# A change to a kernel

A Trainium2 kernel in raw Bass. Each change is traced through the code before it is run; then its result is given, and at the end why.

## The inputs

From the reference program:

~~~python
D_MODEL = 1024
BATCH = 1
SEQ = 512
DEPTH = 1
GRID_W = 64
PLE_DIM = 256
ATT_HEADS = 8
ATT_KV_HEADS = 2
HEAD_DIM = 128
Q_BLOCK = 128
ROPE_THETA = 10000.0
DN_HEADS = 8
DN_DK = 128
DN_DV = 128
CONV_K = 5
CHUNK = 64
EPS = 1e-6
ATT_W = ATT_HEADS * HEAD_DIM
KV_W = ATT_KV_HEADS * HEAD_DIM
DN_KW = DN_HEADS * DN_DK
DN_VW = DN_HEADS * DN_DV
IN_SIZES = (ATT_W, KV_W, KV_W, ATT_W,
            DN_KW, DN_KW, DN_VW, 2 * DN_HEADS, 2 * DN_HEADS, DN_VW,
            D_MODEL, D_MODEL)
IN_W = ATT_W + 2 * KV_W + ATT_W + 2 * DN_KW + DN_VW + 4 * DN_HEADS + DN_VW + 2 * D_MODEL
CTX_LEN = 256
GLA_HEADS = 4
GLA_DK = 64
GLA_DV = 128
GLA_WIDTH = GLA_HEADS * GLA_DV
GATE_RANK = 16
GATE_NORMALIZER = 16.0
POOL_WINDOWS = (2, 4, 8, 16)
POOL_GROUP = 128
POOL_WIDTH = POOL_GROUP * len(POOL_WINDOWS)
MIX_WIDTH = GLA_WIDTH + POOL_WIDTH
Q_COLS = GLA_HEADS * GLA_DK
K_COLS = GLA_HEADS * GLA_DK
V_COLS = GLA_WIDTH
G_COLS = GLA_WIDTH
A_COLS = 2 * GATE_RANK
OFF_K = Q_COLS
def setup_inputs(seed=0):
    out = dict(first_inputs(seed))
    for name, value in second_inputs(seed + 1).items():
        if name != "x":
            out[name + "_2"] = value
    return out
def setup_inputs(seed=0):
    import zlib
    import numpy as np
    out = dict(_drawn_inputs(seed))
    spreads = {}
    factors = {'q_norm': 7.639,
     'k_norm': 8.0,
     'ple_norm': 3.0,
     'norm1_g_2': 3.633,
     'b_decay_2': 3.991,
     'gla_norm_g_2': 23.201,
     'pool_scale_2': 15.747,
     'dn_norm': 5.037,
     'norm_post': 3.817,
     'norm2_g_2': 8.0}
    for name, (base, spread) in spreads.items():
        noise = np.random.default_rng([zlib.crc32(name.encode()), seed]).standard_normal(out[name].shape)
        drawn = base * np.exp(spread * noise) if base else spread * noise
        out[name] = __import__('jax').numpy.asarray(drawn.astype(out[name].dtype))
    for name, factor in factors.items():
        out[name] = (out[name] * factor).astype(out[name].dtype)
    return out
~~~

## The kernel

This version passes the check below. Parts that the changes do not touch are left out, as marked.

~~~python
from contextlib import ExitStack
import numpy as np
import concourse.bass as bass
from concourse import mybir
F32 = mybir.dt.float32
U32 = mybir.dt.uint32
ALU = mybir.AluOpType
ACT = mybir.ActivationFunctionType
AXX = mybir.AxisListType.X
P = 128
SEQ, DM = 512, 1024
NT = SEQ // P
KC = DM // P
EPS = 1e-6
HD = 128
NH, NKV = 8, 2
# ... lines 17 to 21 left out
NTC = CTX // P
CH2 = 64
H2, DK2, DV2 = 4, 64, 128
# ... lines 25 to 35 left out
CK = 64
NCK = SEQ // CK
C_ID, C_ONE = 0, 128
# ... lines 39 to 41 left out
C_BLE = C_DG + CK
C_BGE, C_BGT, C_BLT = C_BLE + P, C_BLE + 2 * P, C_BLE + 3 * P
C_EPS = C_BLE + 4 * P
# ... lines 45 to 48 left out
C_SEL = C_REV + EPG
C_N = C_SEL + 32
V_PRE, V_DN, V_N1, V_N2, V_GLA, V_PS, V_BADA, V_C, V_CC = 0, 8, 9, 17, 25, 26, 30, 78, 86
V_N = 94
# ... lines 53 to 99 left out
class Lane:
    def __init__(self, eng, chain):
        self.eng, self.chain = eng, chain
        self.raised, self.followed = {}, {}
        self.i, self.per, self.at = None, {}, None
    def value(self, table, sem):
        n = table[sem]
        if self.i is None or not self.per.get((id(table), sem), 0):
            return n
        return self.i * self.per[(id(table), sem)] + n
    def did(self, ins, sem=None, also=()):
        sem = self.chain if sem is None else sem
        ins.then_inc(sem, 1)
        self.raised[sem] = self.raised.get(sem, 0) + 1
# ... lines 114 to 122 stand in the diff
    def need(self, sem, n=1):
        self.followed[sem] = self.followed.get(sem, 0) + n
        self.eng.wait_ge(sem, self.value(self.followed, sem))
    def enter(self, i, raised, followed):
        self.i = i
        self.per = {}
        for s, n in raised.items():
            self.raised.setdefault(s, 0)
            self.per[(id(self.raised), s)] = n
# ... lines 132 to 134 left out
        self.at = (dict(self.raised), dict(self.followed))
    def leave(self, turns):
        for table, before in ((self.raised, self.at[0]), (self.followed, self.at[1])):
            for s in table:
                per = self.per.get((id(table), s), 0)
                assert table[s] - before.get(s, 0) == per, (s, table[s] - before.get(s, 0), per)
                table[s] = before.get(s, 0) + turns * per
        self.i, self.per = None, {}
def build(nc, a, out, dumps):
    ctx = ExitStack()
    with ctx:
        def sb(name, *shape):
            return ctx.enter_context(nc.sbuf_tensor(name, [P, *shape], F32))
        def sem(name):
            return ctx.enter_context(nc.semaphore(name))
        const = sb("const", C_N)
        ident = const[:, C_ID:C_ID + P]
        ones = const[:, C_ONE:C_ONE + P]
# ... lines 153 to 156 left out
        blk = [const[:, C_BLE:C_BLE + P], const[:, C_BGE:C_BGE + P]]
        blk_rest = [const[:, C_BGT:C_BGT + P], const[:, C_BLT:C_BLT + P]]
        eps = const[:, C_EPS:C_EPS + 1]
        eps128 = const[:, C_EPS + 1:C_EPS + 2]
        one = const[:, C_EPS + 2:C_EPS + 3]
        fold = const[:, C_SEL:C_SEL + 32]
        wslot01 = sb("wslot01", 2, KC * WC)
        cols = sb("cols", V_N)
# ... lines 165 to 181 left out
        top = [0]
        def at(off, *shape):
            n = int(np.prod(shape))
            assert off + n <= ARENA, (off, n)
            top[0] = off + n
            v = arena[:, off:off + n]
            if len(shape) == 1:
                return v
            names = "abcde"[:len(shape)]
            return v.rearrange(f"p ({' '.join(names)}) -> p {' '.join(names)}",
                               **{k: s for k, s in zip(names[1:], shape[1:])})
        K = 256
        hT = at(0, KC, SEQ)
        mixT = at(16 * K, KC, SEQ)
        B = 32 * K
# ... lines 197 to 228 left out
        top[0] = D + 16 * K
# ... lines 230 to 246 left out
        assert top[0] <= 32 * K
# ... lines 248 to 251 left out
        assert top[0] <= D + 16 * K
# ... lines 253 to 270 left out
        g2T = at(B + 8 * K, H2, SEQ)
        catT = at(B + 16 * K, KC, SEQ)
        k2 = at(B + 48 * K, NT + NTC, 256)
        v2 = at(top[0], NT + NTC, 512)
# ... lines 275 to 277 left out
        bdec = at(top[0], 512)
        wpool = at(top[0], len(WINDOWS), P)
        gtrow = at(top[0], DM)
        la_at = top[0]
        la = at(top[0], NT + NTC, 512)
        G = top[0]
        pm = at(G, 2, NT, SEQ)
        pmT = at(top[0], 2, SEQ)
# ... lines 286 to 291 stand in the diff
        swork = at(top[0], 2, 2, 2, P)
        qb = at(0, 2, 2, SEQ)
        kb = at(8 * K, 2, 2, SEQ)
        sprev = at(16 * K, 2, 2, 8, P)
        wo23 = [at(la_at, KC, WC), at(kst_at, KC, WC)]
# ... lines 297 to 302 stand in the diff
        yacc = x3n
        h3T = h2T
        rowf = at(B + 16 * K, DM)
        rowg = at(B + 20 * K, DM)
        xg = at(16 * K, 2, DM)
        lg = at(16 * K, NT, 4 + NE)
        rgrp = at(top[0], 3, NT, NG)
        rexp = at(top[0], NT, NE)
# ... lines 311 to 322 left out
        assert top[0] <= 24 * K
# ... lines 324 to 348 left out
        assert top[0] <= after_ygat
        top[0] = after_ygat
# ... lines 351 to 362 left out
        pss = ctx.enter_context(nc.psum_tensor("pss", [P, 4, 512], F32))
# ... lines 364 to 374 left out
        s = {n: sem(n) for n in names}
        for n in """mix_kept kk_ready bx_ready be_ready bn_ready bsub_ready rhs_ready ex_ready e_ready cc_ready z_ready
                tte_ready tt_ready vb_ready r_ready vn_ready kdec_ready st_ready o_ready at_pre at_ready sum_ready qs_ready tap_ready rk_in rk_out bt_ready""".split():
            s[n] = sem(n)
        for k in range(4):
            s["ld_w", k] = sem(f"ld_w{k}")
        for k in range(2):
            s["ld_pm", k] = sem(f"ld_pm{k}")
            s["ld_win", k] = sem(f"ld_win{k}")
            s["ld_wout", k] = sem(f"ld_wout{k}")
            s["ygat_ready", k] = sem(f"ygat_ready{k}")
# ... lines 386 to 422 left out
        for key, col, n in (("k2", O2_K, 256), (("v2", 0), O2_V, 256), (("v2", 1), O2_V + 256, 256), ("q2", O2_Q, 256),
# ... lines 424 to 429 left out
        slot_of, before, turn_of, last = [], [], [], {}
        for end, many in slot_group:
            start = len(slot_of)
            for n in range(start, end):
                k = (n - start) % many
                slot_of.append(k)
                before.append(last.get(k, (-1, 0))[0])
                turn_of.append(last.get(k, (-1, 0))[1] + 1)
# ... lines 438 to 450 left out
        for i in range(NH * NT + 2):
# ... lines 452 to 454 left out
                steps.append(("turn", i - 2))
                if (i - 2) % NT == NT - 1:
                    steps.append(("head", (i - 2) // NT))
            if i in (2, 11, 16, 25):
                steps.append(("ada_rows", i))
            if i in (4, 13, 18, 27):
                steps.append(("ada_turn", i))
            if i in (6, 8, 20, 22):
# ... lines 463 to 469 stand in the diff
            return V_CONV + j + (j >= 2) + (j > 12) + (j > 18)
        def step_of(n):
            return (0, n) if n < NCK // 2 else (1, NCK - 1 - n)
        def chunk(q, x):
            c = NCK - 1 - q if x else q
            return slice(c * CK, (c + 1) * CK)
        HX = [slice(0, CK), slice(CK, P)]
        def off_block(g, x):
            lower = x == g
            i, j = (32, 0) if lower else (0, 32)
            return slice(x * CK + i, x * CK + i + 32), slice(x * CK + j, x * CK + j + 32), j, i
        def coef(v, g, q, h, n=1):
            c = g * 32 + q * 8 + h
            return v[:, c:c + n]
        def tap(j, k):
            c = k * 24 + ((j + 8) % 16 if j < 16 else j)
            return ccols[:, c:c + 1]
        def spread(v, n=P):
            return v.unsqueeze(2).broadcast_to([P, v.shape[1], n])
        def over(v, m):
# ... lines 490 to 495 stand in the diff
                c = (3 if n < 4 else 7) - c
            return (NT if n < 4 else 0) + c // 2, c % 2
        def chunk_col(d, n):
            t, u = chunk_at(d, n)
            return 2 * t + u
        def state_at(d, m2, n):
            if n < 4:
                return swork[:, n % 2, d, m2, :]
            if n == 12:
                return None
            t, u = chunk_at(d, n)
            return sprev[:, d, m2, 2 * t + u, :]
        def scale_rows(eng, L, V, g):
            for x in range(2):
                o = inv_N[HX[x], g, :, :]
                b = inv_b[HX[x], g, :]
                rows_ = b.unsqueeze(2).broadcast_to([CK, 32, 32]) if x == g else b.unsqueeze(1).broadcast_to([CK, 32, 32])
                L.did(V.tensor_tensor(o, o, rows_, ALU.mult))
# ... lines 514 to 517 left out
        def eliminate(L, V, g, j):
            m, w = 31 - j, j + 1
            t = inv_p[g][:, 0:m * w].rearrange("p (i c) -> p i c", c=w)
            L.did(V.tensor_tensor(t, inv_N[:, g, j + 1:32, j:j + 1].broadcast_to([P, m, w]),
                                  inv_X[:, g, j:j + 1, 0:w].broadcast_to([P, m, w]), ALU.mult))
# ... lines 523 to 526 left out
        def _(sp):
            issued = [0]
            def load(dst, src, name):
                sp.dma_start(dst, src).then_inc(s[name], 16)
            def stream_to(key):
                while True:
                    n = issued[0]
                    k, src, _, _ = weights[n]
                    if before[n] >= 0:
                        sp.wait_ge(s["w_used"], before[n] + 1)
                    sp.dma_start(slot_view(n), src).then_inc(s["ld_w", slot_of[n]], 16)
# ... lines 538 to 544 left out
            def rows(dst, row, src, n):
                sp.dma_start(dst[row:row + n, :], src.rearrange("(r n) -> r n", n=P)).then_inc(s["ld_vecs"], 16)
# ... lines 547 to 647 left out
        def _(pe):
            L = Lane(pe, None)
            jobs = {"v": 0, "s": 0}
            banks = {"v": psv, "s": pss}
            at_slot = [0]
            mm, tr = nc.tensor.matmul, nc.tensor.transpose
            def bank(r):
                n = jobs[r]
                if n >= 4:
                    pe.wait_ge(s["free_" + r], n - 3)
                jobs[r] += 1
                return banks[r][:, n % 4, :]
# ... lines 660 to 693 left out
            def turn_chunks(v):
# ... lines 695 to 698 left out
                m.then_inc(s["full_s"], 1)
# ... lines 700 to 703 left out
            def ada_rows():
                w = slot(("ada", ada[0]))
                strips(bank("s"), csilu, w, WC).then_inc(s["full_s"], 1)
                used()
                ada[0] += 1
            def ada_turn():
# ... lines 710 to 714 left out
                m.then_inc(s["full_s"], 1)
# ... lines 716 to 732 left out
            strips(bank("s"), w, hT, SEQ).then_inc(s["full_s"], 1)
            used()
            for t in range(NT):
                if t == 1:
# ... lines 737 to 741 left out
                    m.then_inc(s["full_v"], 1)
# ... lines 743 to 757 left out
            for what, i in steps:
                h, t = divmod(i, NT)
                if what == "scores":
                    mm(bank("s"), qkT[:, h, t * P:(t + 1) * P], qkT[:, NH + h // (NH // NKV), :], start=True,
                       stop=True).then_inc(s["full_s"], 1)
# ... lines 763 to 769 left out
                elif what == "head":
                    L.need(s["pT_ready"], NT)
                    kv = 1280 + (i // (NH // NKV)) * HD
                    product(bank("s"), [(atok[:, k, kv:kv + HD], pT[:, i % 2, k, :]) for k in range(NT)])\
                        .then_inc(s["full_s"], 1)
# ... lines 775 to 792 left out
            def grow(n):
                pe.wait_ge(s["rhs_ready"], n + 1)
                mm(bank("v"), same, dRG[:, n % 2, :, :].rearrange("p h f -> p (h f)"), start=True, stop=True)\
                    .then_inc(s["full_v"], 1)
            def key_query(n):
                g, q = step_of(n)
                o = bank("v")
                for h in range(NH):
                    for x in range(2):
                        ck = chunk(q, x)
                        m = mm(o[HX[x], h * CK:(h + 1) * CK], kT[:, h, ck], qT[:, h, ck], start=True, stop=True)
                m.then_inc(s["full_v"], 1)
            def off_first(n):
# ... lines 806 to 814 left out
                m.then_inc(s["full_s"], 1)
            def off_second(n):
# ... lines 817 to 823 left out
                m.then_inc(s["full_s"], 1)
# ... lines 825 to 832 left out
            def new_values(n, hg):
# ... lines 834 to 843 left out
                m.then_inc(s["full_s"], 1)
            def key_values(n, hg):
# ... lines 846 to 851 left out
                for x in range(2):
                    m[x].then_inc(s["full_v"], 1)
            def intra(n, hg):
# ... lines 855 to 861 left out
                m.then_inc(s["full_v"], 1)
            for j in range(24 + 2):
                if j == 2:
# ... lines 865 to 872 left out
                    m.then_inc(s["full_v"], 1)
# ... lines 874 to 881 left out
                if 0 <= i < 16:
# ... lines 883 to 887 left out
                    m.then_inc(s["full_s"], 1)
# ... lines 889 to 891 left out
                if j in KK_AT:
                    pe.wait_ge(s["silu_ready"], NH)
                    for q in KK_AT[j]:
                        o = bank("s")
                        for h in range(NH):
                            for x in range(2):
                                ck = chunk(q, x)
                                m = mm(o[HX[x], h * CK:(h + 1) * CK], kT[:, h, ck], kT[:, h, ck], start=True, stop=True)
                        m.then_inc(s["full_s"], 1)
# ... lines 901 to 1023 left out
            for src, n in ((h2T, SEQ), (hcT, CTX)):
                strips(bank("v"), w, src, n).then_inc(s["full_v"], 1)
            used()
            for b in range(2):
# ... lines 1028 to 1031 left out
                if b == 0:
                    pe.wait_ge(s["ld_small"], 16 * 10)
                    L.need(s["a2_ready"], 2)
                    for t in range(NT + NTC):
                        mm(bank("v"), a2T[:, t * P:(t + 1) * P], wdec, start=True, stop=True)\
                            .then_inc(s["full_v"], 1)
            L.need(s["p2_ready"], 2 * NT)
            for g in range(4 + 1):
                if g < 4:
                    pe.wait_ge(s["ld_pm", g % 2], 16 * (g // 2 + 1))
                    o = bank("v")
                    product(o, [(p2[:, k, g * P:(g + 1) * P], pm[:, g % 2, k, :]) for k in range(NT)])\
                        .then_inc(s["full_v"], 1)
                    pe.drain().then_inc(s["pool_used"], 1)
                if g >= 1:
                    L.need(s["mT_ready"])
                    o = bank("s")
                    mm(o, wpool[:, g - 1, :], pmT[:, (g - 1) % 2, :], start=True, stop=True)\
                        .then_inc(s["full_s"], 1)
            phase(5)
            L.need(s["la_ready"], NT + NTC)
            for d in range(2):
                for m2 in range(2):
                    col = d * 256 + m2 * P
                    o = bank("s")
                    for t in range(NT):
                        m = mm(o[:, t * P:(t + 1) * P], la[:, t, col:col + P], blk[d], start=True, stop=True)
                    m.then_inc(s["full_s"], 1)
                    o = bank("s")
                    for t in range(NTC):
                        m = mm(o[:, t * P:(t + 1) * P], la[:, NT + t, col:col + P], blk[d], start=True, stop=True)
                    m.then_inc(s["full_s"], 1)
            for t in range(NT + NTC):
                o = bank("s")
                for d in range(2):
                    m = mm(o[:, d * 256:(d + 1) * 256], blk_rest[d], la[:, t, d * 256:(d + 1) * 256],
                           start=True, stop=True)
                m.then_inc(s["full_s"], 1)
            L.need(s["kst_ready"], NT + NTC)
            L.need(s["k2_ready"])
            for n in range(12):
# ... lines 1073 to 1093 stand in the diff
                    m = mm(o[:, c * P:(c + 1) * P], mod[:, 16 + c0 + c, 0:1].broadcast_to([P, P]), ident,
                           start=True, stop=True)
# ... lines 1096 to 1119 stand in the diff
            def logits(t):
                L.need(s["h3_ready"])
                L.need(s["half_ready"])
                token_tile("v", wrt, t, h3T, 0, NG + NE)
# ... lines 1124 to 1133 stand in the diff
                    m = mm(first[b][:, 0:WC], catT[:, c, 0:P], wo2[b][:, c, :], start=False, stop=(c == 3))
                m.then_inc(s["full_v"], 1)
            for t in range(1, NT):
                for b in range(4):
                    token_tile("v", wo2[b], t, catT)
                turn_x3(t - 1)
                if t >= 2:
                    logits(t - 2)
# ... lines 1142 to 1145 left out
            for c0 in (0, 4):
                o = bank("v")
                for c in range(4):
                    m = mm(o[:, c * P:(c + 1) * P], mod[:, 40 + c0 + c, 0:1].broadcast_to([P, P]), ident,
                           start=True, stop=True)
                m.then_inc(s["full_v"], 1)
            L.need(s["picked_ready"])
            o = bank("v")
            mm(o[:, 0:NT * NE], const[:, C_LT:C_LT + P], picked.rearrange("p t n -> p (t n)"), start=True, stop=False)
            ahead = before_t.rearrange("p t n -> p (t n)")
            mm(o[:, 0:NT * NE], ones, ahead[:, 0:NT * NE], start=False, stop=True)
            mm(o[:, NT * NE:(NT + 1) * NE], ones, ahead[:, NT * NE:], start=True, stop=True)\
                .then_inc(s["full_v"], 1)
            o = bank("v")
            for t in range(NT):
                L.need(s["table_ready"])
                for k in range(2):
                    slots = tok_at[:, t, k, :, :].rearrange("p r (i x) -> p (r i) x", x=2)
                    for x in range(2):
                        m = mm(o[x * CAP:(x + 1) * CAP, 0:ROUNDS * NP], rplaced[:, 2 * t + k, :], slots[:, :, x],
                               start=(t == 0 and k == 0), stop=(t == NT - 1 and k == 1))
            m.then_inc(s["full_v"], 1)
            pe.wait_ge(s["xg_k0"], 16)
            def turn_xg(o, k, h):
                for c in range(4):
                    m = tr(o[:, c * P:(c + 1) * P], xg[:, k, h * 4 + c::KC], ident)
                m.then_inc(s["full_v"], 1)
            for h in range(2):
                turn_xg(bank("v"), 0, h)
            v0, s0 = jobs["v"], jobs["s"]
            assert s0 % 4 == S_MOE, s0
            rounds = rounds_of(pe)
            with pe.Fori(0, rounds * (NP // 2)) as i:
                nv, ns = [0], [0]
                def vbank():
                    k = nv[0]
                    nv[0] += 1
                    pe.wait_ge(s["free_v"], i * 8 + (v0 + k - 3))
                    return psv[:, (v0 + k) % 4, :]
                def sbank():
                    k = ns[0]
                    ns[0] += 1
                    pe.wait_ge(s["free_s"], i * 4 + (s0 + k - 3))
                    return pss[:, (s0 + k) % 4, :]
                for k in range(2):
# ... lines 1191 to 1197 left out
                    m.then_inc(s["full_s"], 1)
# ... lines 1199 to 1206 left out
                    m.then_inc(s["full_s"], 1)
                    pe.wait_ge(s["ld_wout", k], i * 32 + 32)
                    pe.wait_ge(s["hidT_ready"], i * 2 + (k + 1))
                    for c0 in (0, 512):
# ... lines 1211 to 1215 left out
                        m.then_inc(s["full_v"], 1)
                    pe.drain().then_inc(s["wout_used"], 1)
        @block.scalar
        def _(act):
            L = Lane(act, s["chain_s"])
            seen = [0]
            A = nc.scalar.activation
            def full():
                L.need(s["full_s"])
                seen[0] += 1
                return pss[:, (seen[0] - 1) % 4, :]
            def evict(dst, n, sig, func=ACT.Copy, **kw):
                b = full()
                src = b[:, 0:n]
                if len(dst.shape) == 3:
                    src = src.rearrange("p (a b) -> p a b", b=dst.shape[2])
                L.did(A(dst, src, func, **kw), s[sig] if sig else None, [s["free_s"]])
# ... lines 1233 to 1246 left out
            def turned(dst, t, gains, shifts):
                b = full()
                for c in range(4, KC):
                    o, src = dst[:, c, t * P:(t + 1) * P], b[:, (c - 4) * P:(c - 3) * P]
                    g = gains[:, c:c + 1]
                    if shifts is None:
                        ins = A(o, src, ACT.Copy, scale=g)
                    else:
                        ins = A(o, src, ACT.Identity, scale=g, bias=shifts[:, c:c + 1])
# ... lines 1256 to 1329 left out
            def off_second(n):
# ... lines 1331 to 1333 left out
                for x in range(2):
                    _, jb, _, ic = off_block(g, x)
                    L.did(A(dTT[jb, n % 2, :, ic:ic + 32], b[jb, 0:256].rearrange("p (h n) -> p h n", h=NH), ACT.Copy,
                            scale=-1.0), s["tt_ready"] if x else None, [s["free_s"]] if x else [])
            for j in range(24 + 2):
                if j < 24:
                    act.wait_ge(s["full_v"], conv_job(j) + 1)
# ... lines 1341 to 1365 left out
                if j < 24:
                    L.need(s["conv_ready"])
                    dst = kT[:, j, :] if j < 8 else qT[:, j - 8, :] if j < 16 else cst[:, j % 2, :]
# ... lines 1369 to 1375 left out
            for n in range(NCK):
# ... lines 1377 to 1385 left out
                if n:
                    for hg in range(2):
# ... lines 1388 to 1390 left out
                        for h in range(hg * 4, hg * 4 + 4):
                            o = dQS[:, h, :] if g else oacc[:, q, h, :]
                            ins = A(o, b[:, (h % 4) * HD:(h % 4 + 1) * HD], ACT.Copy, scale=coef(co_eG, g, q, h))
# ... lines 1394 to 1423 left out
            for t in range(NT):
                b = full()
                L.did(A(x1T[:, 4:8, t * P:(t + 1) * P], by4(b), ACT.Copy), None, [s["half_ready"], s["free_s"]])
            for b in range(4):
                for t in range(NT):
                    evict(sg[:, t, b * WC:(b + 1) * WC], WC, "sg_ready", ACT.Sigmoid)
# ... lines 1430 to 1435 left out
            for t in range(NTC):
                evict(k2[:, NT + t, :], 256, None)
            for t in range(NT):
                act.wait_ge(s["x1_ready"], NT + t + 1)
                L.did(A(sg[:, NT - 1, :], x1[:, t, :], ACT.Square, accum_out=ss[:, 32 + t:33 + t]))
            L.did(A(ss[:, 32:32 + NT], ss[:, 32:32 + NT], ACT.Sqrt, bias=eps, scale=1.0 / DM), s["rs_out"])
# ... lines 1442 to 1444 left out
            for t in range(NT):
                evict(k2[:, t, :], 256, None)
            for j in range(2):
                evict(k2T[:, j, :], SEQ, "k2_ready")
            for j in range(2):
                evict(q2T[:, j, :], SEQ, "k2_ready", ACT.Copy, scale=DK2 ** -0.5)
            for j in range(4):
                evict(g2T[:, j, :], SEQ, "k2_ready", ACT.Silu)
            for t in range(NT + NTC):
                L.need(s["absz_ready"])
                L.did(A(zabs[t], zabs[t], ACT.Exp, scale=-1.0))
            for t in range(NT + NTC):
                L.did(A(zabs[t], zabs[t], ACT.Ln, bias=one), s["lz_ready"])
            for g in range(4):
                b = full()
                L.did(A(catT[:, 4 + g, :], b, ACT.Copy, scale=cols[:, V_PS + g:V_PS + g + 1]), s["cat_ready"], [s["free_s"]])
            phase(5)
            for n in range(4):
                d, m2 = divmod(n, 2)
                b = full()
                if n >= 2:
                    act.wait_ge(s["qb_ready"], n - 1)
                L.did(A(eb[:, n % 2, :], b, ACT.Exp, scale=1.0 / GATE_NORM))
                L.did(A(enb[:, n % 2, :], b, ACT.Exp, scale=-1.0 / GATE_NORM))
                ends = b.rearrange("p (c i) -> p c i", i=CH2)[:, :, CH2 - 1 if d == 0 else 0]
                L.did(A(dec2[:, d, m2, 0:8], ends, ACT.Exp, scale=1.0 / GATE_NORM), s["bexp_ready"], [s["free_s"]])
                b = full()
                ends = b[:, 0:CTX].rearrange("p (c i) -> p c i", i=CH2)[:, :, CH2 - 1 if d == 0 else 0]
                L.did(A(dec2[:, d, m2, 8:12], ends, ACT.Exp, scale=1.0 / GATE_NORM), s["bexp_ready"], [s["free_s"]])
# ... lines 1474 to 1490 stand in the diff
                    turned(h3T, t - 1, gain[:, 16:24], mod[:, 24:32, 0])
                root(ss[:, t:t + 1])
            turned(h3T, NT - 1, gain[:, 16:24], mod[:, 24:32, 0])
            L.need(s["lg_ready"])
            L.did(A(lexp, lexp, ACT.Exp), s["lexp_ready"])
            q0 = seen[0]
            act.sem_inc(s["st_y0"], 16)
            act.sem_inc(s["st_y1"], 16)
            rounds = rounds_of(act)
            with act.Fori(0, rounds) as r:
                act.wait_ge(s["combined"], r + 1)
                with act.Fori(0, NP // 2) as ir:
                    i = r * (NP // 2) + ir
                    L.enter(i, {s["sil_ready"]: 2, s["hidT_ready"]: 2, s["free_s"]: 2, s["chain_s"]: 4},
                            {s["full_s"]: 4, s["sil_used"]: 2, s["yb_ready"]: 2})
                    for k in range(2):
                        L.need(s["full_s"])
                        L.need(s["sil_used"])
                        L.did(A(sil[:, k, :], pss[:, (q0 + 2 * k) % 4, 0:DE], ACT.Silu), None, [s["sil_ready"]])
                        L.need(s["full_s"])
                        L.did(A(hidT[:, k, :, :], pss[:, (q0 + 2 * k + 1) % 4, 0:2 * P].rearrange("p (c n) -> p c n", c=2),
                                ACT.Copy), None, [s["hidT_ready"], s["free_s"]])
# ... lines 1513 to 1515 left out
            for t in range(NT):
                act.wait_ge(s["x3_ready"], NT + t + 1)
                L.did(A(ygat[:, 0, t, :], x3[:, t, :], ACT.Square, accum_out=ss[:, t:t + 1]), s["sq_ready"])
                L.did(A(ss[:, t:t + 1], ss[:, t:t + 1], ACT.Sqrt, bias=eps, scale=1.0 / DM), s["rs_out"])
        @block.gpsimd
        def _(pool):
# ... lines 1522 to 1526 left out
            def rows(n):
# ... lines 1528 to 1530 left out
                L.did(TT(dRG[:, n % 2, :, :], spread(coef(co_g, g, q, 0, NH), CK), over(tri64[g], NH), ALU.mult),
                      s["rhs_ready"])
            def diagonal(n):
# ... lines 1534 to 1537 left out
                src = TT32[:, g, q * 8:(q + 1) * 8, :].unsqueeze(2).broadcast_to([P, NH, 2, 32])
                m = diag32.rearrange("p (a n) -> p a n", a=2).unsqueeze(1).broadcast_to([P, NH, 2, 32])
# ... lines 1540 to 1636 left out
        def _(dve):
            L = Lane(dve, s["chain_v"])
            seen = [0]
            V = nc.vector
            def full():
                L.need(s["full_v"])
                seen[0] += 1
                return psv[:, (seen[0] - 1) % 4, :]
# ... lines 1645 to 1653 left out
            def mul(o, x, y, *sig):
                L.did(V.tensor_tensor(o, x, y, ALU.mult), *sig)
            def add(o, x, y, *sig):
                L.did(V.tensor_tensor(o, x, y, ALU.add), *sig)
            def scale(o, x, c, *sig):
# ... lines 1659 to 1678 left out
            for t in range(NT):
# ... lines 1680 to 1690 left out
                sq4 = sqA.rearrange("p h (u n) -> p u h n", u=2)
# ... lines 1692 to 1698 left out
            L.did(V.tensor_copy(gb[:, :, :], b[:, 0:NT * 32].rearrange("p (t n) -> p t n", t=NT)), s["free_v"])
            for i in range(NH * NT + 1):
                if i < NH * NT:
                    dve.wait_ge(s["full_s"], score_job[i] + 1)
# ... lines 1703 to 1825 left out
            for n in range(NCK):
                g, q = step_of(n)
                more = n + 1 < NCK
                if n:
                    for hg in range(2):
                        dve.wait_ge(s["vb_ready"], 2 * n + hg + 1)
                        b = full()
                        for h in range(hg * 4, hg * 4 + 4):
                            ins = V.scalar_tensor_tensor(dVB[:, h, :], b[:, (h % 4) * HD:(h % 4 + 1) * HD],
# ... lines 1835 to 1844 left out
                if more:
                    for hg in range(2):
                        for x in range(2):
# ... lines 1848 to 1853 left out
                            for h in range(hg * 4, hg * 4 + 4):
                                v = state[:, d, h, :]
                                ins = V.scalar_tensor_tensor(v, v, coef(co[:, 6 + x, :], g, q, h),
# ... lines 1857 to 1943 left out
                L.did(V.tensor_copy(v2[:, NT + t, 0:256], b[:, 0:256]), s["free_v"])
            L.need(s["rs_out"])
            L.did(V.reciprocal(ss[:, 32:32 + NT], ss[:, 32:32 + NT]))
            phase(4)
            for t in range(NT):
                scale(xn[:, t, :], x1[:, t, :], ss[:, 32 + t:33 + t], s["x2_ready"])
            for t in range(NT):
                turned(h2T, t, gain[:, 0:8], mod[:, 0:8, 0], "h2_ready")
            for b2 in range(2):
                for t in range(NT + (NTC if b2 else 0)):
                    b = full()
                    L.did(V.tensor_copy(v2[:, t, b2 * 256:(b2 + 1) * 256], b[:, 0:256]), s["free_v"])
            for c0, n in ((0, SEQ), (SEQ, CTX)):
                b = full()
                L.did(V.tensor_copy(a2T[:, c0:c0 + n], b[:, 0:n]), s["a2_ready"], [s["free_v"]])
            for b2 in range(2):
                for t in range(NT):
                    b = full()
                    L.did(V.tensor_copy(p2[:, t, b2 * 256:(b2 + 1) * 256], b[:, 0:256]), s["p2_ready"],
                          [s["free_v"]])
                if b2 == 0:
                    dve.wait_ge(s["ld_small"], 16 * 10)
                    for t in range(NT + NTC):
                        z = la[:, t, :]
                        b = full()
                        add(z, b, bdec, s["free_v"])
                        L.did(V.scalar_tensor_tensor(zabs[t], z, -1.0, z, ALU.mult, ALU.max), s["absz_ready"])
            for g in range(4):
                b = full()
                if g >= 2:
                    dve.wait_ge(s["cat_ready"], g - 1)
                L.did(V.tensor_copy(pmT[:, g % 2, :], b), s["mT_ready"], [s["free_v"]])
# ... lines 1976 to 1981 left out
            for n in range(4):
                d, m2 = divmod(n, 2)
                L.need(s["bexp_ready"], 2)
                mul(qb[:, d, m2, :], q2T[:, m2, :], eb[:, n % 2, :])
                mul(kb[:, d, m2, :], k2T[:, m2, :], enb[:, n % 2, :], s["qb_ready"])
            for t in range(NT + NTC):
                L.need(s["kexp_ready"])
                kv = kst[:, t, :].rearrange("p (d n) -> p d n", d=2)
                mul(kv, kv, k2[:, t, :].unsqueeze(1).broadcast_to([P, 2, 256]), s["kst_ready"])
            L.did(V.memset(swork[:, 0, :, :, :], 0.0))
            for n in range(12):
# ... lines 1993 to 2023 stand in the diff
                turned(h3T, t, gain[:, 16:24], mod[:, 24:32, 0], "h3_ready")
            def logits(t):
                b = full()
                L.did(V.tensor_copy(lg[:, t, :], b[:, 0:NG + NE]), s["free_v"])
            for t in range(NT):
                for b2 in range(4):
                    cs = slice(b2 * WC, (b2 + 1) * WC)
                    b = full()
                    mul(tmp, b[:, 0:WC], gtrow[:, cs], s["free_v"])
# ... lines 2033 to 2041 left out
                scale(x3n[:, t, :], x3[:, t, :], ss[:, t:t + 1], s["x3_ready"])
# ... lines 2043 to 2047 left out
            scale(rthr, iota[:, 1:ROUNDS], float(CAP))
            def along(v, m):
                return v.unsqueeze(2).broadcast_to([P, v.shape[1], m])
            def first_largest(hot, at_, v, most, tmp):
# ... lines 2052 to 2054 left out
                mul(tmp, tmp, over(rev[:, 0:n], NT))
# ... lines 2056 to 2060 left out
            ghot_e = ghot.unsqueeze(3).broadcast_to([P, NT, NG, EPG])
            by_group = rexp.rearrange("p t (g e) -> p t g e", g=NG)
            mul(by_group, lg[:, :, 4:36].rearrange("p t (g e) -> p t g e", g=NG), ghot_e)
            L.did(V.tensor_reduce(rin, rexp.rearrange("p t (g e) -> p t e g", g=NG), AXX, ALU.add))
            first_largest(rhot[:, 0], at1, rin, e1, rtmp)
            L.did(V.scalar_tensor_tensor(rin, rhot[:, 0], -1e30, rin, ALU.mult, ALU.add))
# ... lines 2067 to 2090 left out
                L.did(V.tensor_copy(rowg[:, c0:c0 + 512], b), s["free_v"])
# ... lines 2092 to 2106 left out
            L.did(V.tensor_reduce(tmax[:, 2:3], b[:, NT * NE:(NT + 1) * NE], AXX, ALU.max), s["free_v"])
# ... lines 2108 to 2134 left out
            with dve.Fori(0, rounds) as r:
# ... lines 2136 to 2153 left out
                for t in range(NT):
                    if t % 2 == 0:
                        dve.wait_ge(s["ygat_ready", t // 2], r * (32 * NT // 2) + 32 * NT // 2)
                    for k in range(2):
                        ins = V.scalar_tensor_tensor(yacc[:, t, :], ygat[:, k, t, :], ewt[:, t, k:k + 1],
                                                     yacc[:, t, :], ALU.mult, ALU.add)
                        ins.then_inc(s["yacc_ready"], 1)
# ... lines 2161 to 2185 left out
~~~

## The check

Each version is built for the chip and then run in the instruction-level simulator with its race detector on. The run must end, and the outputs must be finite and agree with the reference within bounds. A version can fail by a data race, a semaphore race, a deadlock, NaN or inf, wrong values, a read of memory that it has not written, or a refusal by the build. The simulator fills memory that was never written with NaN and refuses most reads of bytes that still belong to an earlier tile.

## Change 1, to the kernel above

~~~diff
--- before.py
+++ after.py
@@ -114,9 +114,10 @@
         self.eng.wait_ge(sem, self.value(self.raised, sem))
         for s in also:
             self.raise_(s)
-    def go(self, ins):
-        ins.then_inc(self.chain, 1)
-        self.raised[self.chain] = self.raised.get(self.chain, 0) + 1
+    def go(self, ins, sem=None):
+        sem = self.chain if sem is None else sem
+        ins.then_inc(sem, 1)
+        self.raised[sem] = self.raised.get(sem, 0) + 1
     def raise_(self, sem, n=1):
         self.raised[sem] = self.raised.get(sem, 0) + n
         self.eng.sem_inc(sem, n)
@@ -286,6 +287,8 @@
         top[0] = G + 2048
         kst_at = top[0]
         kst = at(top[0], NT + NTC, 512)
+        sq4 = at(top[0], H2, SEQ)
+        top[0] -= H2 * SEQ
         eb = at(top[0], 2, SEQ)
         enb = at(top[0], 2, SEQ)
         dec2 = at(top[0], 2, 2, 12)
@@ -297,6 +300,7 @@
         scm01, scm23 = at(G, 4, SEQ), at(B + 66 * K, 4, SEQ)
         scm = [scm01[:, n] for n in range(4)] + [scm23[:, n] for n in range(4)]
         zab = at(24 * K, 4, 512)
+        rr = zab[:, 0]
         zabs = [zab[:, n] for n in range(4)] + [at(B + 16 * K, 2, 512)[:, n] for n in range(2)]
         x3 = x1
         x3n = at(B, NT, DM)
@@ -463,7 +467,7 @@
                 steps.append(("gate", 4 + (6, 8, 20, 22).index(i)))
         S_ATT = 2 + 4 + 24 + 1 + 12 + 4 + 16
         score_job = {i: S_ATT + n for n, (what, i) in enumerate(steps) if what == "scores"}
-        S_MOE = 3
+        S_MOE = 0
         KK_AT = {8: (0, 1), 9: (2, 3)}
         V_CONV = 4 + 1 + 8
         def conv_job(j):
@@ -490,6 +494,7 @@
             return v.unsqueeze(1).broadcast_to([P, m, v.shape[1]])
         def by4(v):
             return v.rearrange("p (h n) -> p h n", h=4)
+        S_NORM = 364
         def chunk_at(d, n):
             c = n if n < 4 else n - 4
             if d:
@@ -1073,21 +1078,24 @@
                 for d in range(2):
                     t, u = chunk_at(d, n)
                     o = bank("v")
+                    tok = slice(u * CH2, (u + 1) * CH2)
                     for m2 in range(2):
-                        m = mm(o[:, m2 * 256:(m2 + 1) * 256],
-                               kst[u * CH2:(u + 1) * CH2, t, d * 256 + m2 * P:d * 256 + (m2 + 1) * P],
-                               v2[u * CH2:(u + 1) * CH2, t, m2 * 256:(m2 + 1) * 256], start=True, stop=True)
+                        for hh in range(2):
+                            h = 2 * m2 + hh
+                            m = mm(o[HX[hh], m2 * P:(m2 + 1) * P], kst[tok, t, d * 256 + h * 64:d * 256 + (h + 1) * 64],
+                                   v2[tok, t, h * P:(h + 1) * P], start=True, stop=True)
                     m.then_inc(s["full_v"], 1)
-                if n < 2 * H2:
-                    h, d = divmod(n, 2)
-                    m2, hp = h // 2, slice((h % 2) * 64, (h % 2) * 64 + 64)
+                if n % 2 == 0 and n < 2 * H2:
+                    m2, d = divmod(n // 2, 2)
                     if n == 0:
                         L.need(s["qb_ready"], 4)
-                    o = bank("v")
+                    o = [bank("v"), bank("v")]
                     for t in range(NT):
                         tk = slice(t * P, (t + 1) * P)
-                        m = mm(o[:, tk], kb[hp, d, m2, tk], qb[hp, d, m2, tk], start=True, stop=True)
-                    m.then_inc(s["full_v"], 1)
+                        m = [mm(o[hh][:, tk], kb[HX[hh], d, m2, tk], qb[HX[hh], d, m2, tk], start=True, stop=True)
+                             for hh in range(2)]
+                    for hh in range(2):
+                        m[hh].then_inc(s["full_v"], 1)
             for c0 in (0, 4):
                 o = bank("v")
                 for c in range(4):
@@ -1096,24 +1104,21 @@
                 m.then_inc(s["full_v"], 1)
             L.need(s["sc_ready"], 2 * H2)
             L.need(s["sprev_ready"])
-            for h in range(H2 + 1):
-                if h < H2:
-                    m2, hp = h // 2, slice((h % 2) * 64, (h % 2) * 64 + 64)
-                    o = bank("s")
-                    for d in range(2):
+            for m2 in range(2):
+                o = [bank("s"), bank("s")]
+                for d in range(2):
+                    for hh in range(2):
+                        h = 2 * m2 + hh
                         for t in range(NT):
                             tk = slice(t * P, (t + 1) * P)
-                            mm(o[:, tk], v2[:, t, h * P:(h + 1) * P], scm[2 * h + d][:, tk],
+                            mm(o[hh][:, tk], v2[:, t, h * P:(h + 1) * P], scm[2 * h + d][:, tk],
                                start=(d == 0 and t == 0), stop=False, skip_group_check=True)
-                        for c in range(8):
-                            ck = slice(c * CH2, (c + 1) * CH2)
-                            m = mm(o[:, ck], sprev[hp, d, m2, c, :], qb[hp, d, m2, ck], start=False,
-                                   stop=(d == 1 and c == 7), skip_group_check=True)
-                    m.then_inc(s["full_s"], 1)
-                if h >= 1:
-                    L.need(s["sq2_ready"])
-                    o = bank("s")
-                    mm(o, ones, eb[:, (h - 1) % 2, :], start=True, stop=True).then_inc(s["full_s"], 1)
+                    for c in range(8):
+                        ck = slice(c * CH2, (c + 1) * CH2)
+                        m = [mm(o[hh][:, ck], sprev[HX[hh], d, m2, c, :], qb[HX[hh], d, m2, ck], start=False,
+                                stop=(d == 1 and c == 7), skip_group_check=True) for hh in range(2)]
+                for hh in range(2):
+                    m[hh].then_inc(s["full_s"], 1)
             wo2 = [slot(("wo2", 0)), slot(("wo2", 1))] + wo23
             pe.wait_ge(s["ld_small"], 16 * 12)
             pe.wait_ge(s["ld_wrt"], 32)
@@ -1124,10 +1129,21 @@
             def turn_x3(t):
                 L.need(s["x3_ready"])
                 turn_features(x3n[:, t, :])
+            L.need(s["sq2_ready"], H2)
+            o = bank("s")
+            for h in range(H2):
+                m = mm(o[h * 32:(h + 1) * 32, :], ones[:, 0:32], sq4[:, h, :], start=True, stop=True)
+            m.then_inc(s["full_s"], 1)
             first = [bank("v") for _ in range(4)]
             for b in range(4):
                 for c in range(4, KC):
                     mm(first[b][:, 0:WC], catT[:, c, 0:P], wo2[b][:, c, :], start=(c == 4), stop=False)
+            L.need(s["o2_ready"])
+            assert jobs["s"] == S_NORM, jobs["s"]
+            for h in range(H2):
+                hq = slice(h * 32, (h + 1) * 32)
+                mm(bank("s"), fold[hq, 0:1].broadcast_to([32, P]), rr[hq, :], start=True, stop=True)\
+                    .then_inc(s["full_s"], 1)
             L.need(s["cat_ready"], 8)
             for b in range(4):
                 for c in range(4):
@@ -1474,17 +1490,13 @@
             for t in range(NT + NTC):
                 evict(kst[:, t, :], 512, "kexp_ready", ACT.Exp, scale=1.0 / GATE_NORM)
             L.need(s["qb_ready"], 4)
-            for h in range(H2 + 1):
-                if h < H2:
-                    b = full()
-                    L.did(A(eb[:, h % 2, :], b, ACT.Square), s["sq2_ready"])
-                    L.did(A(catT[:, h, :], b, ACT.Copy), s["rt2_ready"], [s["free_s"]])
-                if h >= 1:
-                    b = full()
-                    if h >= 3:
-                        act.wait_ge(s["o2_ready"], h - 2)
-                    L.did(A(enb[:, (h - 1) % 2, :], b, ACT.Sqrt, bias=eps, scale=1.0 / DV2), s["rt2_ready"],
-                          [s["free_s"]])
+            for h in range(H2):
+                b = full()
+                L.did(A(sq4[:, h, :], b, ACT.Square), s["sq2_ready"])
+                L.did(A(catT[:, h, :], b, ACT.Copy), s["rt2_ready"], [s["free_s"]])
+            evict(rr, SEQ, "rt2_ready", ACT.Sqrt, bias=eps, scale=1.0 / DV2)
+            L.need(s["full_s"], H2)
+            seen[0] += H2
             act.sem_inc(s["phase"])
             for t in range(NT):
                 if t:
@@ -1993,31 +2005,34 @@
                 for d in range(2):
                     b = full()
                     c = chunk_col(d, n)
-                    for m2 in range(2):
-                        src = state_at(d, m2, n)
-                        dst = state_at(d, m2, n + 1)
-                        if dst is None:
-                            continue
-                        for hh in range(2):
-                            hp = slice(hh * 64, hh * 64 + 64)
-                            L.did(V.scalar_tensor_tensor(dst[hp, :], src[hp, :], dec2[hp, d, m2, c:c + 1],
-                                                         b[hp, m2 * 256 + hh * P:m2 * 256 + (hh + 1) * P],
-                                                         ALU.mult, ALU.add))
-                    L.raise_(s["free_v"])
-                if n < 2 * H2:
-                    b = full()
-                    mul(by4(scm[n]), by4(b), over(blk[n % 2], 4), s["sc_ready"], [s["free_v"]])
+                    if n == 11:
+                        L.raise_(s["free_v"])
+                        continue
+                    ins = [V.scalar_tensor_tensor(state_at(d, m2, n + 1), state_at(d, m2, n), dec2[:, d, m2, c:c + 1],
+                                                  b[:, m2 * P:(m2 + 1) * P], ALU.mult, ALU.add) for m2 in range(2)]
+                    L.go(ins[0])
+                    if d:
+                        L.did(ins[1], s["free_v"])
+                    else:
+                        L.go(ins[1], s["free_v"])
+                if n % 2 == 0 and n < 2 * H2:
+                    m2, d = divmod(n // 2, 2)
+                    for hh in range(2):
+                        b = full()
+                        mul(by4(scm[2 * (2 * m2 + hh) + d]), by4(b), over(blk[d], 4), s["sc_ready"], [s["free_v"]])
             L.raise_(s["sprev_ready"])
             for c0 in (0, 512):
                 b = full()
                 L.did(V.tensor_copy(gtrow[:, c0:c0 + 512], b), s["free_v"])
             for h in range(H2):
-                L.need(s["rt2_ready"], 3 if h == 0 else 2 if h < H2 - 1 else 1)
-                r = enb[:, h % 2, :]
-                L.did(V.reciprocal(r, r))
-                mul(r, r, catT[:, h, :])
-                L.did(V.scalar_tensor_tensor(catT[:, h, :], r, cols[:, V_GLA:V_GLA + 1], g2T[:, h, :],
-                                             ALU.mult, ALU.mult), s["o2_ready"], [s["cat_ready"]])
+                L.need(s["rt2_ready"])
+                o = catT[:, h, :]
+                L.did(V.scalar_tensor_tensor(o, o, cols[:, V_GLA:V_GLA + 1], g2T[:, h, :], ALU.mult, ALU.mult))
+            L.need(s["rt2_ready"])
+            L.did(V.reciprocal(rr, rr), s["o2_ready"])
+            for h in range(H2):
+                dve.wait_ge(s["full_s"], S_NORM + h + 1)
+                mul(catT[:, h, :], catT[:, h, :], pss[:, (S_NORM + h) % 4, :], s["cat_ready"], [s["free_s"]])
             L.did(V.memset(zero, 0.0))
             tmp = scm01[:, 0, 0:WC]
             def turned_x3(t):
~~~

### Trace

1. Hunks in order.
- `go` gains a semaphore argument.
- `sq4` is placed where `eb` and `enb` go. `rr = zab[:, 0]`.
- `S_MOE` goes from 3 to 0, and `S_NORM = 364` is new.
- PE: state products go to `[HX[hh], m2*P...]`. Scores go two heads at a time into two v banks, outputs two heads at a time into two s banks. One job of sums of squares is added and four broadcast jobs read `rr`.
- ACT: squares into `sq4`, one `evict(rr...)`, then `seen[0] += H2`.
- DVE: full-partition state updates through `go`, paired masks, gains before the norm, one reciprocal, and four multiplies out of `pss`.

2. Space. `kst` ends at kst_at + 3072 words. `sq4` takes 4·512 = 2048 words from there, and `top[0] -= H2 * SEQ` gives them back; `eb` and `enb` take 1024 each, the same bytes. ACT writes `sq4` after `L.need(s["qb_ready"], 4)`. That semaphore rises on the `kb` multiply, the last reader of each `eb`/`enb` pair. The DVE body assigns its own local `sq4`; PE and ACT see the outer one.

3. `rr` is words 6144..6655. `sprev` at 4096 holds 4096 words, so `rr` lies on `sprev[:, 1, 0, 0:4, :]`. Is it overwritten while still read? The last readers are the output matmuls. The job summing squares comes after them on PE, and matmuls complete in program order. ACT writes `rr` only after that job's `full_s`, so the reads are over. `xg` ends at 6144, and the `lg` group is asserted to end by `24 * K` = 6144.

4. State products. For n=0, d=0, m2=0: `kst` columns of head 0 against `v2` of head 0 go to partitions 0..63, columns 0..127; head 1 goes to partitions 64..127. Both take the row tile of `tok`, so two row tiles never meet in one bank. Each matmul has start and stop and none accumulates, so cleared bits do no harm. DVE reads `b[:, m2*P:(m2+1)*P]` with 128-partition states: the same heads on the same halves as before. Operands are one SBUF tensor, one PSUM tensor and a [P,1] scalar, all from partition 0, which is legal.

5. Are state updates ordered without a wait after each? At each n, d=0 issues m2=0 (chain) and m2=1 (`free_v`); d=1 issues two more and waits through `did` on `free_v`. The four destinations are distinct and no instruction reads another's result at that n. The Trainium skill's PSUM page makes the Vector queue strict FIFO, so the waited last one covers the earlier three. At n=3 the destination becomes `sprev`, at n=10 the update writes state 11, and at n=11 two bare raises follow an n=10 that was waited. `sprev_ready` is therefore sound.

6. v-bank counts. PE takes two banks for the states at each n, then two more at n=0,2,4,6; DVE consumes in that order. Masks: n=0 gives `scm` 0 and 2, n=2 gives 1 and 3, n=4 gives 4 and 6, n=6 gives 5 and 7. `sc_ready` reaches 8 = `2 * H2`. Row tiles 0..63 and 64..127 write different banks, `o[0]` and `o[1]`.

7. Output products. Each `o[hh]` starts at d=0, t=0; t=1..3 find clear bits and overwrite; the rest adds. Stop comes at d=1, c=7. Two signals per m2 make four s jobs, as ACT expects in order h=0..3.

8. Norm. `ones[:, 0:32]` fills quadrant h with the sum for head h: four column tiles, one row tile, one bank. `rr` holds 128 written partitions. `fold[hq, 0:1]` must sum to one over each 32 rows; its contents are left out, but its 32-column width fits a repeated identity. The four broadcasts use different row tiles in four different banks.

9. Counts. Old s jobs here were 8, new ones are 4+1+4 = 9, so 3 becomes 0 modulo 4. 364 is asserted and 364+4 = 368 fits. ACT's `seen` adds four after waiting on four. `rt2_ready` is 4+1 = 5 raised and 4+1 needed. `sq2_ready` is 4 and 4. `o2_ready` is 1 and 1. `cat_ready` is 4 from ACT and 4 from DVE, against PE's 8.

10. `mul(catT..., s["cat_ready"], [s["free_s"]])` makes DVE wait for `cat_ready >= 1..4` by its own count. ACT has already raised 4, so these waits pass at once and `free_s` may rise before the multiply has read its bank. Who reuses that bank? Jobs 364..367 are one per bank, and the next s jobs, 368..371, are in `turn_x3`, before the expert loop. PE takes them after `x3_ready`, which comes from later DVE work with chain waits; FIFO completion puts the PSUM reads first. PE's own wait for 8 counts real completions, so `catT` is safe too.

11. Can PE's `free_s` wait be met by the wrong increment? Job 367 waits for 364. ACT's raise for job 363 follows its wait on `rt2_ready`, while DVE may go reciprocal, `o2_ready`, job 364, multiply, raise. By edges alone the DVE raise could supply the 364th. The bytes stay safe, since `rr` was complete before `o2_ready` and that implies ACT's read of bank 3 was complete. Only the count's source is ambiguous. Whether the detector reports it is not settled by printed lines; ACT's raise comes far sooner in time. This remains the chief C risk.

12. Deadlock. ACT's `phase` raise now comes after PE's norm jobs, which follow the waits on `wo2` slots, `ld_small` and `ld_wrt`. If SP held those loads for that raise, a cycle would close. The SP lines are left out, so this stays open. On printed lines the loop PE sums, ACT root, DVE reciprocal, PE broadcast, DVE multiply advances: DVE has freed the `gtrow` banks before it waits, so `first` can take four v banks.

13. Weights and order of operations: gain and gate are multiplied before the norm factor, which is algebraically equal. `scm01` as `tmp` is written after PE has passed its readers.

14. Weighing: no certain fault follows from the printed lines. Ranked risks are the ambiguous `free_s` count at job 367, then the hidden phase gate. The riskiest new access is the DVE read of `pss` with its weak `cat_ready` wait, closed by the banks not being reused before `x3_ready`. The forecast is that the check is passed.

Verdict before the run: it passes the check (chance of passing: 66 in 100).

### Result

The version failed with a semaphore race.

~~~text
SemaphoreRace: DVE (I-10443) increments semaphore 107:free_s from 364 to 365 and is not ordered after PE (I-5087)'s wait for it >= 364, which can be met by Activation (I-7566) (incremented it to 364) and also by this update: on hardware the wait may pass after either.
~~~

## Trying a fix

Step 11 found this: PE's wait for 364 is `bank("s")` of job 367, and DVE's 364-to-365 raise frees job 364, ordered after neither that wait nor ACT's raise. All four banks must be taken before job 364; step 10's weak `cat_ready` wait also goes onto DVE's chain.

~~~diff
--- before.py
+++ after.py
@@ -1141,7 +1141,8 @@
             L.need(s["o2_ready"])
             assert jobs["s"] == S_NORM, jobs["s"]
+            norms = [bank("s") for _ in range(H2)]
             for h in range(H2):
                 hq = slice(h * 32, (h + 1) * 32)
-                mm(bank("s"), fold[hq, 0:1].broadcast_to([32, P]), rr[hq, :], start=True, stop=True)\
+                mm(norms[h], fold[hq, 0:1].broadcast_to([32, P]), rr[hq, :], start=True, stop=True)\
                     .then_inc(s["full_s"], 1)
             L.need(s["cat_ready"], 8)
@@ -2033,5 +2034,5 @@
             for h in range(H2):
                 dve.wait_ge(s["full_s"], S_NORM + h + 1)
-                mul(catT[:, h, :], catT[:, h, :], pss[:, (S_NORM + h) % 4, :], s["cat_ready"], [s["free_s"]])
+                mul(catT[:, h, :], catT[:, h, :], pss[:, (S_NORM + h) % 4, :], None, [s["cat_ready"], s["free_s"]])
             L.did(V.memset(zero, 0.0))
             tmp = scm01[:, 0, 0:WC]
~~~

PE now passes its waits for 361 to 364 before the matmul of job 364, and DVE raises `free_s` only after that job's `full_s`, so every DVE raise follows the wait. ACT reaches 364 without needing a broadcast, so no new cycle arises. The job count stays 368, and `cat_ready` still reaches 8. What remains is a fault hidden behind the first: likely the unprinted load gates or contents of `fold`. Chance of passing: 84 in 100.

The patched version passed the check.

The pass confirms the order for job 367 and leaves no cycle; the patched version was not run on a chip. Taking `norms` first cures the fault and gives up starting the early broadcasts before ACT's last release. The `cat_ready` edit serialises the multiplies, and no run tested it alone. The try's "must" is too strong, since another place is ACT's root of `rr`: raising `free_s` before `rt2_ready` would order the DVE raises behind ACT's. That form was not run.

## Why change 1 failed

Where every increment adds 1, as on `free_s` here, an increment that a wait did not count must be ordered after that wait or after the increments that it counted. `did` lets ACT raise `rt2_ready` first and `free_s` by a separate `sem_inc`, so DVE's path gave neither order. In the old norm code ACT alone raised `free_s`. For this pair only the checker objects: bank 3 was read before `rt2_ready` rose (not run on a chip).

The trace in hindsight. Step 11 found the exact pair and numbers, then set it aside: "Whether the detector reports it is not settled by printed lines; ACT's raise comes far sooner in time." The list of failures names "a semaphore race", and likely timing is not an order. Byte safety, which the step showed correctly, does not answer a semaphore race. Step 14 then turned a shown ambiguity into a risk and forecast a pass.

Step 10 is right that `cat_ready` waits of 1 to 4 can be met by ACT's four raises. The message does not concern that weak wait, and the patched version replaces it with a wait on DVE's chain. The phase gate left open in step 12 is unchanged there, and that version finished.

To carry over. When a change lets a second engine release banks on a shared counting semaphore, each release adding 1, check each pending wait near the handover: for each such wait, every increment of the new engine that the wait does not count must be ordered after that wait or after the increments that it counted, even where the bytes are already safe.
